# A change to a kernel

A Trainium2 kernel in Tile. Each change is traced through the code before it is run; then its result is given, and at the end why.

## The inputs

From the reference program:

~~~python
D_MODEL = 1024
BATCH = 1
SEQ = 1024
DEPTH = 1
CHUNK = 64
D_SSM = D_MODEL // 2
SSM_GROUP = 16
N_GROUPS = D_SSM // SSM_GROUP
STATE = 64
N_HEADS = 8
HEAD_DIM = 64
D_ATTN = N_HEADS * HEAD_DIM
D_IN = D_SSM + 3 * D_ATTN
D_FF = 4 * D_MODEL
Q_BLOCK = 128
EPS = 1e-6
DT_MIN = 1e-3
DT_MAX = 1e-1
kernel_name = "hybrid_s5_stickbreaking_gated_block"
_drawn_inputs = setup_inputs
def setup_inputs(seed: int = 0) -> dict:
    key = jax.random.key(seed)
    ks = jax.random.split(key, 22)
    f32 = jnp.float32
    def nrm(k, shape, scale):
        return jax.random.normal(k, shape, f32) * scale
    x = nrm(ks[0], (BATCH, SEQ, D_MODEL), 1.0)
    norm_mix = 1.0 + nrm(ks[1], (DEPTH, D_MODEL), 0.02)
    w_in = nrm(ks[2], (DEPTH, D_MODEL, D_IN), D_MODEL ** -0.5)
    A_re = -0.5 + nrm(ks[3], (DEPTH, N_GROUPS, STATE), 0.01)
    A_im = jnp.pi * jnp.arange(STATE, dtype=f32) + nrm(ks[4], (DEPTH, N_GROUPS, STATE), 0.01)
    log_dt = jax.random.uniform(ks[5], (DEPTH, N_GROUPS), f32, math.log(DT_MIN), math.log(DT_MAX))
    B_re = nrm(ks[6], (DEPTH, N_GROUPS, STATE, SSM_GROUP), (2 * SSM_GROUP) ** -0.5)
    B_im = nrm(ks[7], (DEPTH, N_GROUPS, STATE, SSM_GROUP), (2 * SSM_GROUP) ** -0.5)
    C_re = nrm(ks[8], (DEPTH, N_GROUPS, SSM_GROUP, STATE), STATE ** -0.5)
    C_im = nrm(ks[9], (DEPTH, N_GROUPS, SSM_GROUP, STATE), STATE ** -0.5)
    D_skip = nrm(ks[10], (DEPTH, D_SSM), 1.0)
    w_glu = nrm(ks[11], (DEPTH, D_SSM, D_SSM), D_SSM ** -0.5)
    b_glu = nrm(ks[12], (DEPTH, D_SSM), 0.02)
    w_up_ssm = nrm(ks[13], (DEPTH, D_SSM, D_MODEL), D_SSM ** -0.5)
    w_up_attn = nrm(ks[14], (DEPTH, D_ATTN, D_MODEL), D_ATTN ** -0.5)
    w_gate = nrm(ks[15], (DEPTH, D_MODEL, 2 * D_MODEL), D_MODEL ** -0.5)
    b_gate = nrm(ks[16], (DEPTH, 2 * D_MODEL), 0.02)
    w_out = nrm(ks[17], (DEPTH, D_MODEL, D_MODEL), D_MODEL ** -0.5)
    norm_mlp = 1.0 + nrm(ks[18], (DEPTH, D_MODEL), 0.02)
    w_ff1 = nrm(ks[19], (DEPTH, D_MODEL, D_FF), D_MODEL ** -0.5)
    w_ff2 = nrm(ks[20], (DEPTH, D_FF, D_MODEL), D_FF ** -0.5)
    norm_final = 1.0 + nrm(ks[21], (D_MODEL,), 0.02)
    return {"x": x, "norm_mix": norm_mix, "w_in": w_in, "A_re": A_re, "A_im": A_im,
            "log_dt": log_dt, "B_re": B_re, "B_im": B_im, "C_re": C_re, "C_im": C_im,
            "D_skip": D_skip, "w_glu": w_glu, "b_glu": b_glu, "w_up_ssm": w_up_ssm,
            "w_up_attn": w_up_attn, "w_gate": w_gate, "b_gate": b_gate, "w_out": w_out,
            "norm_mlp": norm_mlp, "w_ff1": w_ff1, "w_ff2": w_ff2, "norm_final": norm_final}
def setup_inputs(seed=0):
    import zlib
    import numpy as np
    out = dict(_drawn_inputs(seed))
    spreads = {}
    factors = {'norm_mix': 5.266,
     'A_re': 200.0,
     'A_im': 79.128,
     'log_dt': 81.368,
     'B_re': 157.36,
     'B_im': 155.744,
     'C_re': 155.568,
     'C_im': 160.472,
     'b_glu': 29.336,
     'b_gate': 8.0,
     'norm_mlp': 3.335,
     'norm_final': 21.186}
    for name, (base, spread) in spreads.items():
        noise = np.random.default_rng([zlib.crc32(name.encode()), seed]).standard_normal(out[name].shape)
        drawn = base * np.exp(spread * noise) if base else spread * noise
        out[name] = __import__('jax').numpy.asarray(drawn.astype(out[name].dtype))
    for name, factor in factors.items():
        out[name] = (out[name] * factor).astype(out[name].dtype)
    return out
~~~

## The kernel

This version passes the check below. Parts that the changes do not touch are left out, as marked.

~~~python
import math
from contextlib import ExitStack
import concourse.bass as bass
import concourse.tile as tile
from concourse import mybir
from concourse._compat import with_exitstack
F32 = mybir.dt.float32
F32R = mybir.dt.float32r
BF16 = mybir.dt.bfloat16
I32 = mybir.dt.int32
AF = mybir.ActivationFunctionType
ALU = mybir.AluOpType
PSUM = bass.MemoryType.PSUM
P = 128
T = 1024
D = 1024
KB = D // P
TB = T // P
NH = 8
GP = 16
L = 8
EPS = 1e-6
MASKED = -1.0e30
MAGIC = 12582912.0
GATES = list(range(16))
PLAIN = 1
BEFORE_Y = 18
SUMS_EACH = 3
BESIDE_Y = 4
LOADS = [(2, 3), (6, 0)]
ONACT = ()
TLO = (0, 1, 2, 3)
TTAG = ("raw", "q", "raw", "q")
ADDG = (1,)
SUMG = (3, 5, 6, 7)
SQA = (0, 2, 3, 4, 6)
LOV = (3,)
BETWEEN = ["", "", "", "", "0", "1", "2", "3"]
WOV = ()
WOR = ["raw", "raw", "raw", "q", "raw", "q", "raw", "q"]
WOA = (0, 1)
WOAT = (5, 6)
MGG = ()
LAGS = (6, 7)
SLOTS = {"raw": 2, "w": 6, "q": 3, "h": 8, "a": 24, "e": 6, "t": 2}
BANKS = {"mm": 2, "z": 3, "tr": 2, "av": 1}
@with_exitstack
def layer_kernel(ctx: ExitStack, tc: tile.TileContext, a, out):
    nc = tc.nc
    V, G, S, PE = nc.vector, nc.gpsimd, nc.scalar, nc.tensor
    cp = ctx.enter_context(tc.tile_pool(name="const", bufs=1))
    sb = ctx.enter_context(tc.tile_pool(name="slots", bufs=1))
    pp = ctx.enter_context(tc.tile_pool(name="psum", bufs=1, space=PSUM))
    dp = ctx.enter_context(tc.tile_pool(name="dram", bufs=1, space=bass.MemoryType.DRAM))
    count = [0]
    def stored(x, queue):
        count[0] += 1
        d = dp.tile([P, 1024], F32, tag=f"dram{count[0]}", name=f"dram{count[0]}")
        queue.dma_start(d, x)
        return d
    def load(src, tag):
        x = slot(tag)
        nc.sync.dma_start(x, src)
        return x
    def slot(tag, dtype=F32, cols=1024):
        count[0] += 1
        return sb.tile([P, cols], dtype, tag=tag, bufs=SLOTS[tag], name=f"{tag}{count[0]}")
    def bank(tag, dtype=F32):
        count[0] += 1
        return pp.tile([P, 512], dtype, tag=tag, bufs=BANKS[tag], name=f"{tag}{count[0]}")
    def f32(x):
        return x.bitcast(F32)
    iext = cp.tile([P, 15, 16], F32, name="iext")
    G.memset(iext, 0.0)
    G.affine_select(out=iext[:, 0:8, :].rearrange("p a b -> p (a b)"),
                    in_=iext[:, 0:8, :].rearrange("p a b -> p (a b)"),
                    compare_op=ALU.not_equal, fill=1.0, base=0, pattern=[[-1, P]], channel_multiplier=1)
    iflat = iext.rearrange("p a b -> p (a b)")
    ident = iflat[:, 0:P]
    identb = cp.tile([P, P], BF16, name="identb")
    V.tensor_copy(identb, ident)
    maskb = cp.tile([P, P], BF16, name="maskb")
    G.memset(maskb, 0.0)
    G.affine_select(out=maskb, in_=maskb, compare_op=ALU.is_gt, fill=MASKED, base=0, pattern=[[-1, P]],
                    channel_multiplier=1)
    vec = cp.tile([P, 36], F32, name="vec")
    ones = cp.tile([P, 1], F32, name="ones")
    V.memset(ones, 1.0)
    S.activation(ones, ones, AF.Sqrt)
    def load_w(src, tag="w"):
        return split_w(load(src, "raw"), tag)
    def split_w(raw, tag="w"):
        hi, lo = slot(tag, F32R), slot(tag, F32R)
        S.activation(hi, raw, AF.Copy)
        G.tensor_tensor(lo, raw, f32(hi), op=ALU.subtract)
        return hi, lo
    def ts(o, x, s1, op0, s2=None, op1=None, eng=None):
        if op1 is None:
            (eng or V).tensor_scalar(o, x, s1, None, op0=op0)
        else:
            (eng or V).tensor_scalar(o, x, s1, s2, op0=op0, op1=op1)
    def tt(o, x, y, op, eng=None):
        (eng or V).tensor_tensor(o, x, y, op=op)
    def stt(o, x, s, y, op0, op1):
        V.scalar_tensor_tensor(o, x, s, y, op0=op0, op1=op1)
    def mm3(ps, lh, rh, first, last, step=None):
        PE.matmul(ps, lhsT=lh[0], rhs=rh[0], start=first, stop=False)
        if step:
            step()
        PE.matmul(ps, lhsT=lh[0], rhs=rh[1], start=False, stop=False)
        if step:
            step()
        PE.matmul(ps, lhsT=lh[1], rhs=rh[0], start=False, stop=last)
    def at(x, *idx):
        return tuple(y[idx] for y in x)
    def project_T(wt, act, nkb, half, tag, off=0):
        ps = bank(tag)
        ht = slice(half * 512, half * 512 + 512)
        for kb in range(nkb):
            ws = slice(off + kb * P, off + kb * P + P)
            mm3(ps, at(wt, slice(None), ws), at(act[kb], slice(None), ht), kb == 0, kb == nkb - 1)
        return ps
    stat = cp.tile([P, 8, 8], F32, name="stat")
    def rstd_of(tb, n):
        ss, m, s, y, t = (stat[:, i, tb:tb + n] for i in range(5))
        V.tensor_scalar(m, ss, 1.0 / D, EPS, op0=ALU.mult, op1=ALU.add)
        S.activation(s, m, AF.Sqrt)
        V.reciprocal(y, s)
        V.tensor_tensor(t, y, y, op=ALU.mult)
        V.tensor_tensor(t, t, m, op=ALU.mult)
        V.tensor_scalar(t, t, -0.5, 1.5, op0=ALU.mult, op1=ALU.add)
        V.tensor_tensor(y, y, t, op=ALU.mult)
        return y
    def square_sum(nat, tb, junk, on_act):
        ss = stat[:, 0, tb:tb + 1]
        if on_act:
            S.activation(junk, nat, AF.Square, accum_out=ss)
        else:
            V.scalar_tensor_tensor(junk, nat, 1.0, nat, op0=ALU.mult, op1=ALU.mult, accum_out=ss)
    def normed(nat, tb, tag):
        ys = [slot(tag) for _ in nat]
        for i, (x, y) in enumerate(zip(nat, ys)):
            square_sum(x, tb + i, y, i == 0 or tb % 4 == 0)
        r = rstd_of(tb, len(nat))
        for i, (x, y) in enumerate(zip(nat, ys)):
            V.tensor_scalar(y, x, r[:, i:i + 1], None, op0=ALU.mult)
        return ys
    def transposed(ys, tb, write, pairs=((0, 1), (2, 3), (4, 5), (6, 7))):
        n = len(ys)
        for kbs in pairs:
            ps = bank("tr")
            for j in range(2):
                for i in range(n):
                    PE.transpose(ps[:, (n * j + i) * P:(n * j + i + 1) * P], ys[i][:, kbs[j] * P:(kbs[j] + 1) * P],
                                 ident)
            write(kbs, tb, [ps[:, j * n * P:(j + 1) * n * P] for j in range(2)])
    def gain(gcol, kb):
        return vec[:, gcol + kb:gcol + kb + 1]
    def split_into(dst, gcol):
        def write(kbs, tb, parts):
            for kb, pj in zip(kbs, parts):
                hi, lo = dst(kb, tb)
                S.activation(hi, pj, AF.Copy, scale=gain(gcol, kb))
                V.scalar_tensor_tensor(lo, pj, gain(gcol, kb), f32(hi), op0=ALU.mult, op1=ALU.subtract)
        return write
# ... lines 166 to 169 left out
    def load_in(n):
        for tb in range(len(xs), len(xs) + n):
            xs.append(load(a["x"][tb * P:(tb + 1) * P, :], "e" if tb < 6 else "t"))
    for n, m in LOADS:
        load_in(n)
        for j in range(len(raw_w), len(raw_w) + m):
            raw_w.append(load(a["wqkv"][4 * j], "raw" if j < 2 else "q"))
    nc.sync.dma_start(sm[:, 0:48], a["ssm_v"])
    last_norm = [None]
    def norm_in(tb):
        for i in range(2):
            square_sum(xs[tb + i], tb + i, slot("w"), tb + i in SQA)
        r = rstd_of(tb, 2)
        for i in range(2):
            last_norm[0] = V.tensor_scalar(xs[tb + i], xs[tb + i], r[:, i:i + 1], None, op0=ALU.mult)
    def turn_in(kb, tb, n):
        ps = bank(("tr", "tr", "z", "z", "av")[kb % 5])[:, 0:n * P]
        for i in range(n):
            PE.transpose(ps[:, i * P:(i + 1) * P], xs[tb + i][:, kb * P:(kb + 1) * P], ident)
        hi, lo = at(uT[kb], slice(None), slice(tb * P, (tb + n) * P))
        S.activation(hi, ps, AF.Copy, scale=gain(0, kb))
        V.scalar_tensor_tensor(lo, ps, gain(0, kb), f32(hi), op0=ALU.mult, op1=ALU.subtract)
    norm_in(0)
    w_of = [(slot("a", F32R), slot("a", F32R)) for _ in range(3)]
    for (hi, lo), x in zip(w_of, raw_w):
        S.activation(hi, x, AF.Copy)
    for o in range(0, 1024, 256):
        for (hi, lo), x in zip(w_of, raw_w):
            tt(lo[:, o:o + 256], x[:, o:o + 256], f32(hi[:, o:o + 256]), ALU.subtract, G)
    raw_w = w_of
    raws = [slot("q") for _ in range(3)]
    def raw_out(r, ps, half):
        S.activation(r[:, half * 512:half * 512 + 512], ps, AF.Copy)
    ps = [bank("mm"), bank("mm"), bank("z")]
    for tb in (0, 2):
# ... lines 205 to 207 left out
        for kb in range(KB):
            for p, wt in zip(ps, raw_w):
                ws = slice(kb * P, kb * P + P)
                mm3(p[:, tk], at(wt, slice(None), ws), at(uT[kb], slice(None), tk), kb == 0, kb == KB - 1)
        if tb == 0:
            norm_in(2)
    for r, p in zip(raws, ps):
        raw_out(r, p, 0)
    norm_in(4)
# ... lines 217 to 220 left out
    raw_of = {}
    for j, (r, wt) in enumerate(zip(raws, raw_w)):
        raw_out(r, project_T(wt, uT, KB, 1, "mm"), 1)
        raw_of[j, 0] = stored(r, nc.sync)
    nc.sync.dma_start(pk, a["ssm_bc"])
    gates = {}
    for m in GATES[0:PLAIN]:
        wt, g = load_w(a["wgate"][m], "a"), slot("raw")
        for half in range(2):
            ps = project_T(wt, uT, KB, half, "mm")
# ... lines 231 to 235 left out
    def small(n=1):
        i = nsm[0]
        nsm[0] += n
        x = sm[:, i * 16:(i + n) * 16]
        return x if n == 1 else x.rearrange("p (n c) -> p n c", n=n)
    with tc.issue_after(last_norm[0].ins):
        pv = small(3)
        lre, lim, ldt = pv[:, 0], pv[:, 1], pv[:, 2]
        def rounded(x, scale):
            n = small()
            ts(n, x, scale, ALU.mult)
            ts(n, n, MAGIC, ALU.add)
            ts(n, n, MAGIC, ALU.subtract)
            return n
        def horner(z, coef):
            q = small()
            ts(q, z, coef[-1], ALU.mult)
            for c in coef[-2::-1]:
                stt(q, q, c, z, ALU.add, ALU.mult)
            return q
        def exp_parts(x):
            xc = small()
            ts(xc, x, -88.0, ALU.max, 89.0, ALU.min)
            n = rounded(xc, 1.4426950408889634)
            r = small()
# ... lines 261 to 275 left out
        dt, _ = exp_parts(ldt)
# ... lines 277 to 293 left out
        cm1, st = small(), small()
# ... lines 295 to 303 left out
        def set_im(l, writer):
            writer(apm[:, l, 1])
            ts(apm[:, l, 0], apm[:, l, 1], -1.0, ALU.mult)
        set_im(0, lambda o: tt(o, er, st, ALU.mult))
        wi = apm[:, 0, 1]
        for l in range(1, 10):
# ... lines 310 to 312 left out
            tt(pr[l], t1, t2, ALU.subtract)
            set_im(l, lambda o: stt(o, ar, 2.0, ai, ALU.mult, ALU.mult))
        den, cfr, cfi = small(), small(), small()
        tt(t1, lre, lre, ALU.mult)
# ... lines 317 to 340 left out
    def bc(x, q, n):
        return x[:, q * 4:q * 4 + 4].unsqueeze(2).unsqueeze(3).to_broadcast([P, 4, n, 16])
    def tmps(n, second):
        w = 4 * n * 16
        o = 512 if second else 0
        return [tmp[:, o + i * w:o + (i + 1) * w].rearrange("p (g n c) -> p g n c", g=4, n=n) for i in range(2)]
    def cmul(dr, di, sr, si, ar, ai, n, conj):
        ta, tb = tmps(n, conj)
        tt(ta, sr, ar, ALU.mult)
        tt(tb, si, ai, ALU.mult)
        tt(dr, ta, tb, ALU.add if conj else ALU.subtract)
        tt(ta, si, ar, ALU.mult)
        tt(tb, sr, ai, ALU.mult)
        tt(di, ta, tb, ALU.subtract if conj else ALU.add)
    aqs = []
    for q in range(4):
# ... lines 357 to 361 left out
        for l in range(3):
            n = 1 << l
            src, dst = slice(8 - n, 8), slice(8 - 2 * n, 8 - n)
            cmul(av[:, 0, :, dst], av[:, 1, :, dst], av[:, 0, :, src], av[:, 1, :, src],
                 bc(pr[l], q, n), bc(apm[:, l, 1], q, n), n, False)
        aqs.append(aq.rearrange("p (r g x) -> p r g x", r=2, g=4))
    for q in range(4):
        gq = slice(q * 4, q * 4 + 4)
        cq = slot("raw")
        cv = cq.rearrange("p (g r s c) -> p g r s c", r=2, g=4, s=L)
        cmul(cv[:, :, 0, 0:1], cv[:, :, 1, 0:1], c_re[:, gq].unsqueeze(2), c_im[:, gq].unsqueeze(2),
             bc(pr[0], q, 1), bc(apm[:, 0, 0], q, 1), 1, True)
        ts(cv[:, :, 1, 0:1], cv[:, :, 1, 0:1], -1.0, ALU.mult)
        for l in range(3):
            n = 1 << l
            src, dst = slice(0, n), slice(n, 2 * n)
            cmul(cv[:, :, 0, dst], cv[:, :, 1, dst], cv[:, :, 0, src], cv[:, :, 1, src],
                 bc(pr[l], q, n), bc(apm[:, l, 1], q, n), n, True)
        cst.append(stored(cq, nc.sync))
    def state_weights(q):
        bq = slot("e")
        for gh in range(2):
            ps = bank("tr")
            for i in range(2):
                for r in range(2):
                    j = i * 2 + r
                    PE.transpose(ps[:, j * P:(j + 1) * P], aqs[q][:, r, gh * 2 + i], ident)
            S.activation(bq[:, gh * 512:(gh + 1) * 512], ps, AF.Copy)
        bst.append(bq.rearrange("p (g r x) -> p g r x", g=4, r=2))
    cb2 = cbd.rearrange("p (g r x) -> p g r x", g=GP, r=2)
    kc = dsk
    def lag(i):
        g, r = i // 2, i % 2
        PE.matmul(lag_ps[:, g * 32:g * 32 + 32], lhsT=aqs[g // 4][:, r, g % 4], rhs=cb2[:, g, r],
                  start=r == 0, stop=r == 1)
# ... lines 397 to 399 left out
    for s in range(L):
        ps = bank("mm")
        for kb in range(KB):
            step = (lambda: lag(next(lags))) if s in LAGS else None
            mm3(ps, at(uT[kb], slice(None), slice(s, T, L)),
                at(wss[kb // 2], slice(None), slice((kb % 2) * 512, (kb % 2) * 512 + 512)), kb == 0, kb == KB - 1, step)
        for j in range(4):
            o = uq[j].rearrange("p (g s c) -> p s g c", g=8, s=L)[:, s]
# ... lines 408 to 413 left out
    for q in range(4):
        x = slot("t")
        for gh in range(2):
# ... lines 417 to 419 left out
            S.activation(x[:, gh * 512:(gh + 1) * 512], ps, AF.Copy)
        xq.append(stored(x, nc.sync))
        s = slot("e")
        sv = s.rearrange("p (r g k) -> p r g k", r=2, g=4)
        V.memset(sv[:, :, :, 0:1], 0.0)
        for r in range(2):
# ... lines 426 to 430 left out
            S.activation(sv[:, r, :, 1:P], ps.rearrange("p (g k) -> p g k", g=4)[:, :, 0:P - 1], AF.Copy)
        sq.append(s)
    lh, rh = slice(0, 512), slice(512, 1024)
    u_of = {n: [at(uT[k + 4 * (n > 1)], slice(None), rh if n == 3 else lh) for k in range(4)] for n in (1, 2, 3)}
    u_of.update({n: [None] * 4 for n in (4, 5, 6, 7)})
    def differences(k):
# ... lines 437 to 443 left out
        for n, x, tag in ((6, g[:, rh], "hwwa"), (7, f[:, rh], "hwwa"), (4, g[:, lh], "hwwq"), (5, f[:, lh], "")):
            if n == 5:
                hi, lo = at(uT[k], slice(None), rh)
            else:
                x2 = slot(tag[k], F32R)
# ... lines 449 to 452 left out
    def pipelined(items, ahead):
        for i in range(len(items) + ahead):
            if i < len(items):
                items[i][0]()
            if i >= ahead:
                items[i - ahead][1]()
                yield
    def projected(blocks):
        st = {}
        src = [a["wgate"][p] if j == "g" else a["wqkv"][4 * j + p] for j, p in blocks]
        def keep(i):
            (j, p), r = blocks[i], st["r"][i]
            if j == "g":
                S.activation(r, r, AF.Sigmoid, bias=vec[:, 16 + p:17 + p])
                gates[p] = stored(r, nc.sync)
            else:
                raw_of[j, p] = stored(r, nc.sync)
        def operands(n):
            if n == 1:
                st["a"] = [load(x, "raw") for x in src]
            a11, a12, a21, a22 = (x[:, o] for x in st["a"] for o in (lh, rh))
            if n == 5:
                st["s"] = slot("a")
                tt(st["s"][:, lh], a21, a22, ALU.add, G if 5 in SUMG else V)
                tt(st["s"][:, rh], st["s"][:, lh], a11, ALU.subtract, G if 6 in SUMG else V)
            if "s" in st:
                s, t = st["s"][:, lh], st["s"][:, rh]
                if n == 7:
                    tt(s, a11, a21, ALU.subtract, G if 7 in SUMG else V)
                elif n == 3:
                    tt(t, a12, t, ALU.subtract, G if 3 in SUMG else V)
            x = a11 if n == 1 else a12 if n == 2 else a22 if n == 4 else s if n in (5, 7) else t
            w = slot("a", F32R)
            S.activation(w[:, lh], x, AF.Copy)
            tt(w[:, rh], x, f32(w[:, lh]), ALU.subtract, V if n in LOV else G)
            st[n] = w
        def product(n):
            ps, w = bank("mm"), st[n]
            for kb in range(4):
                ks = slice(kb * P, kb * P + P)
                mm3(ps, (w[:, lh][:, ks], w[:, rh][:, ks]), u_of[n][kb], kb == 0, kb == 3)
            if n == 1:
                st["r"] = [slot("a"), slot("a")]
            (c11, c12), (c21, c22) = ((r[:, lh], r[:, rh]) for r in st["r"])
            if n == 1:
                S.activation(c21, ps, AF.Copy)
            elif n == 2:
                tt(c11, ps, c21, ALU.add)
            elif n == 5:
                S.activation(c22, ps, AF.Copy)
            elif n == 6:
                tt(c12, ps, c21, ALU.add)
            elif n == 7:
                tt(c21, ps, c12, ALU.add)
                tt(c12, c12, c22, ALU.add, G if 0 in ADDG else V)
                tt(c22, c22, c21, ALU.add, G if 1 in ADDG else V)
            elif n == 3:
                tt(c12, ps, c12, ALU.add)
                keep(0)
            elif n == 4:
                tt(c21, ps, c21, ALU.add)
                keep(1)
        return [(lambda n=n: operands(n), lambda n=n: product(n)) for n in (1, 2, 5, 6, 7, 3, 4)]
    for k in (3, 0, 1, 2):
        differences(k)
    def prefix_sums():
        for l, first in [(l, (2 << l) - 1) for l in range(7)] + [(l, (3 << l) - 1) for l in range(5, -1, -1)]:
            n = (P - 1 - first) // (2 << l) + 1
            gap = 2 << l
            for q in range(4):
                sv = sq[q].rearrange("p (r g k) -> p r g k", r=2, g=4)
                dst = sv[:, :, :, first:first + (n - 1) * gap + 1:gap]
                src0 = first - (1 << l)
                src = sv[:, :, :, src0:src0 + (n - 1) * gap + 1:gap]
                ta, tb = (tree[q % 2][:, i * 8 * n:(i + 1) * 8 * n].rearrange("p (r g k) -> p r g k", r=2, g=4)
# ... lines 528 to 535 left out
    def ssm_y(q):
        c, x, tq = load(cst[q], "h"), load(xq[q], "h"), slot("h")
        tv = tq.rearrange("p (g t c) -> p t g c", g=8, t=L)
        for tb in range(2):
# ... lines 540 to 563 left out
        S.activation(w, w, AF.Sigmoid, scale=2.0 * math.sqrt(2.0 / math.pi) * 0.044715)
# ... lines 565 to 567 left out
        for th in range(2):
# ... lines 569 to 571 left out
            S.activation(rv[:, th * 4:th * 4 + 4], ps.rearrange("p (t k) -> p t k", t=4), AF.Copy)
        yT.append(stored(r, nc.sync))
    rest = [(j, p) for p in range(1, 4) for j in range(3)] + [("g", m) for m in GATES[PLAIN:]]
    fill = pipelined([x for i in range(0, len(rest), 2) for x in projected(rest[i:i + 2])], 2)
    left = len(rest) // 2 * 7 - BEFORE_Y - 4 * BESIDE_Y
    tree = [slot("t"), slot("t")]
    sums = prefix_sums()
    for n in range(BEFORE_Y):
        next(fill)
        for _ in range(SUMS_EACH):
            next(sums, None)
    for _ in sums:
        pass
    for q in range(4):
        ssm_y(q)
        for _ in range(BESIDE_Y):
            next(fill)
    def split(x, tag):
        hi, lo = slot(tag, F32R), slot(tag, F32R)
        S.activation(hi, x, AF.Copy)
        V.tensor_tensor(lo, x, f32(hi), op=ALU.subtract)
        return hi, lo
    ya, heads, coming_in = [], {}, {}
    half_of = [slice(0, 64), slice(64, 128)]
    def head_in(p):
        coming_in[p] = [load(raw_of[j, p], tag) for j, tag in enumerate("hhq")]
    def converted(p):
        q, k, v = coming_in[p]
        vt = slot("h")
        for th in range(2):
            ps = bank("tr")
            for i in range(4):
                j = th * 4 + i
                PE.transpose(ps[:, i * P:(i + 1) * P], v[:, j * P:(j + 1) * P], ident)
            S.activation(vt[:, th * 512:(th + 1) * 512], ps, AF.Copy)
        heads[p] = q, k, vt
    def weights(p, i, ws):
        q, k, _ = heads[p]
# ... lines 610 to 614 left out
        for e in range(2):
            if nch == 1:
                x = slot("e")
                bf.append((x[:, 0:512], x[:, 512:1024]))
            else:
                bf.append((slot("e"), slot("e")))
        for j in range(nch):
            ks = slice(j * cw, (j + 1) * cw)
            last = j == nch - 1
            ps = [bank("z") for _ in range(2)]
            for e, rows in enumerate(half_of):
                PE.matmul(ps[e][:, 0:cw], lhsT=q[rows, it], rhs=k[rows, ks], start=True, stop=not last)
            if last:
# ... lines 628 to 634 left out
        for b, f in bf:
            fr = f[:, 0:wid][:, ::-1]
            V.tensor_tensor_scan(fr, fr, fr, 1.0, op0=ALU.mult, op1=ALU.bypass)
            tt(b[:, 0:wid - 1], b[:, 0:wid - 1], f[:, 1:wid], ALU.mult, V)
            ws.append(b)
        yield
    sums_of, turns = [None], [0, None]
    def attended(p, i, ws):
        vt = heads[p][2]
        wts = {}
        def turned(jp):
            blocks = [(j, e) for j in range(2 * jp, min(2 * jp + 2, i + 1)) for e in range(2)]
            ps = bank("tr")
            for n, (j, e) in enumerate(blocks):
                PE.transpose(ps[:, n * P:(n + 1) * P], ws[e][:, j * P:(j + 1) * P], ident)
            w = len(blocks) * P
            if turns[0] % 2 == 0:
                turns[1] = slot("t")
            wt = turns[1][:, turns[0] % 2 * 512:turns[0] % 2 * 512 + 512]
            turns[0] += 1
            S.activation(wt[:, 0:w], ps[:, 0:w], AF.Copy)
            wts[jp] = wt
        def product(jp):
            if jp == 0 and i % 4 == 0:
                sums_of[0] = bank("av")
            o, wt = sums_of[0][:, i % 4 * P:(i % 4 + 1) * P], wts[jp]
            for n, j in enumerate(range(2 * jp, min(2 * jp + 2, i + 1))):
                for e, rows in enumerate(half_of):
                    PE.matmul(o[rows], lhsT=vt[:, j * P + e * 64:j * P + e * 64 + 64],
                              rhs=wt[:, (2 * n + e) * P:(2 * n + e + 1) * P], start=j == 0, stop=j == i)
            if jp == i // 2 and i % 4 == 3:
                if i == 3:
                    ya.append(slot("q"))
                S.activation(ya[p][:, i // 4 * 512:i // 4 * 512 + 512], sums_of[0], AF.Copy)
                if p < 3 and i == 7:
                    ya[p] = stored(ya[p], nc.sync)
        return [(lambda jp=jp: turned(jp), lambda jp=jp: product(jp)) for jp in range(i // 2 + 1)]
    units = [(p, i) for p in range(4) for i in range(TB)]
    head_in(0)
    converted(0)
    ws = []
    for _ in weights(0, 0, ws):
        pass
    late = None
    for k, (p, i) in enumerate(units):
        if i == 4 and p < 3:
            head_in(p + 1)
        if i == 7 and p < 3:
            converted(p + 1)
        ws_next = []
        coming = weights(*units[k + 1], ws_next) if k + 1 < len(units) else iter(())
        next(coming, None)
        steps = attended(p, i, ws)
        here = left * (k + 1) // len(units) - left * k // len(units)
        for n, (turned, product) in enumerate(steps):
            turned()
            for _ in range(here * (n + 1) // len(steps) - here * n // len(steps)):
                next(fill, None)
            if late:
                late()
            late = product
            next(coming, None)
        for _ in coming:
# ... lines 698 to 700 left out
    for _ in fill:
        pass
    def gated(fb, y, wup, m, tag):
        if fb % 2 == 0:
            ups[0] = load_w(a[wup][fb // 2])
        g, o = load(gates[m], "q"), slot(tag)
        for half in range(2):
            ht = slice(half * 512, half * 512 + 512)
            pu = project_T(ups[0], y, 4, half, "z", off=(fb % 2) * 512)
            tt(o[:, ht], pu, g[:, ht], ALU.mult)
        return o
    ups = [None]
    yT = [load(y, "a") for y in yT]
    ysp = [split(x, "a") for x in yT]
    sig = []
    for m in range(4):
# ... lines 717 to 719 left out
        for half in range(2):
            ht = slice(half * 512, half * 512 + 512)
            ps = project_T(wt, ysp, 4, half, "mm", off=(m % 2) * 512)
            S.activation(o[:, ht], ps, AF.Sigmoid, bias=vec[:, 32 + m:33 + m])
        sig.append(o)
    ys = []
    for m in range(4):
        tt(sig[m], sig[m], yT[m], ALU.mult)
        ys.append(split(sig[m], "h"))
    yap = [split(load(x, "t") if p < 3 else x, "a") for p, x in enumerate(ya)]
    m1 = [gated(fb, ys, "wups", fb, "e" if fb < 4 else "a") for fb in range(KB)]
    wo, mg = [], []
    def load_wo(kb):
        raw = load(a["wout"][kb], WOR[kb])
        wo.append([slot("a" if kb in WOA else "w", F32R), slot("a", F32R)])
        for fh, x in enumerate(wo[kb]):
            y = raw[:, fh * 512:fh * 512 + 512]
            S.activation(x[:, 0:512], y, AF.Copy)
            tt(x[:, 512:1024], y, f32(x[:, 0:512]), ALU.subtract, V if kb in WOV else G)
    for fb in range(KB):
        o = gated(fb, yap, "wupa", KB + fb, "q")
        tt(o, o, m1[fb], ALU.add, G if fb in MGG else V)
        mg.append([])
        for half, tag in ((0, "eeeeeett"[fb]), (1, "a")):
            x, y = slot(tag, F32R), o[:, half * 512:half * 512 + 512]
            S.activation(x[:, 0:512], y, AF.Copy)
            tt(x[:, 512:1024], y, f32(x[:, 0:512]), ALU.subtract)
            mg[fb].append(x)
        for _ in range(WOAT.count(fb)):
            load_wo(len(wo))
    hs = []
    while len(wo) < KB:
        load_wo(len(wo))
    def load_x(tb, tag):
        x = slot(tag)
        nc.sync.dma_start(x, a["x"][tb * P:(tb + 1) * P, :])
        hs.append(x)
    def out_proj(tbs, steps={}, fhs=(0, 1), tags=("mm", "mm", "z", "z")):
        parts = [(tb, fh, bank(tag)) for (tb, fh), tag in zip([(tb, fh) for tb in tbs for fh in fhs], tags)]
        for kb in range(KB):
            for tb, fh, ps in parts:
                x, o, y = mg[kb][tb // 4], tb % 4 * P, wo[kb][fh]
                mm3(ps, (x[:, o:o + P], x[:, 512 + o:512 + o + P]), (y[:, 0:512], y[:, 512:1024]), kb == 0, kb == KB - 1)
            if kb in steps:
                steps[kb]()
        for tb, fh, ps in parts:
            o = hs[tb][:, fh * 512:fh * 512 + 512]
            tt(o, ps, o, ALU.add)
    NC = 16
    NS = 7
    cut = [slot("a" if kb < 6 else "h", F32R) for kb in range(KB)]
    b_of = {1: cut[0:4], 2: cut[4:8], 3: [], 4: [], 5: [], 6: [], 7: []}
    def halves(x, o, n=256):
        return x[:, o:o + n], x[:, 512 + o:512 + o + n]
    def first_half(tb):
        transposed(normed(hs[tb:tb + 2], tb, "q"), tb, split_into(lambda kb, t: halves(cut[kb], t * P), 8))
    def second_half(kbs, tb, parts):
        o, m = (tb - 4) * P, parts[0].shape[-1]
        k = kbs[0]
        if tb == 4:
            for i, n in enumerate((5, 7, 6, 3, 4)):
                b_of[n].append(slot("waaa"[k] if 5 * k + i < 16 else "te"[i % 2], F32R))
        f, t = slot("e"), slot("e")
        f4 = [f[:, i * m:i * m + m] for i in range(4)]
        t4 = [t[:, i * m:i * m + m] for i in range(4)]
        for i, j in ((0, k), (3, k + 4)):
            hi, lo = halves(cut[j], o, m)
            tt(f4[i], f32(hi), f32(lo), ALU.add, G)
        S.activation(f4[1], parts[0], AF.Copy, scale=gain(8, k))
        S.activation(f4[2], parts[1], AF.Copy, scale=gain(8, k + 4))
        tt(t[:, 0:2 * m], f[:, m:3 * m], f[:, 0:2 * m], ALU.subtract)
        tt(t4[2], f4[2], t4[0], ALU.subtract)
# ... lines 792 to 796 left out
    def load_ff1(c, j, tag=None):
        return load(a["wff1"][2 * c + j], tag or ("raw" if c % 2 == 0 else "e"))
    banks8 = ["z", "mm", "tr", "z", "mm", "tr", "z", "av"]
    nb = [0]
    def next_bank():
        nb[0] += 1
        return bank(banks8[nb[0] % 8])
    def ff1(c, raw, tag="q"):
        st = {}
        eng = V if c < 2 else G
        def sum_a(n):
            k1 = raw[0]
            a11, a12 = k1[:, lh], k1[:, rh]
            if n in (1, 2):
                return a11 if n == 1 else a12
            a21, a22 = raw[1][:, lh], raw[1][:, rh]
            if n == 4:
                return a22
# ... lines 815 to 817 left out
            if n == 5:
                tt(s, a21, a22, ALU.add, eng)
                tt(t, s, a11, ALU.subtract, eng)
            elif n == 7:
                tt(s, a11, a21, ALU.subtract, eng)
            elif n == 3:
                tt(t, a12, t, ALU.subtract, eng)
            return {5: s, 6: t, 7: s, 3: t}[n]
        def square(x, i):
            stt(x, x, 0.0, x, ALU.max, ALU.mult)
            hid[c][i] = stored(x, nc.scalar)
        def parts(n, tag="a"):
            x = sum_a(n)
            w = slot(tag, F32R)
            S.activation(w[:, lh], x, AF.Copy)
            tt(w[:, rh], x, f32(w[:, lh]), ALU.subtract, V if n in (1, 4) or c < 2 else G)
            st[n] = w
        def begin(n, tag_ps=None):
            st["ps", n] = bank(tag_ps) if tag_ps else next_bank()
        def step(n, kb):
            w, y = st[n], b_of[n][kb]
            ks = slice(kb * P, kb * P + P)
            mm3(st["ps", n], (w[:, lh][:, ks], w[:, rh][:, ks]), (y[:, lh], y[:, rh]), kb == 0, kb == 3)
        def finish(n):
# ... lines 842 to 844 left out
            if n == 5:
                st["r"].append(slot("q"))
            r1, r2 = st["r"][0], st["r"][-1]
            c11, c21, c12, c22 = r1[:, lh], r1[:, rh], r2[:, lh], r2[:, rh]
            if n == 1:
                S.activation(c11, ps, AF.Copy)
                S.activation(c21, ps, AF.Copy)
            elif n == 2:
                tt(c11, ps, c11, ALU.add)
            elif n == 5:
                S.activation(c22, ps, AF.Copy)
            elif n == 6:
                tt(c12, ps, c21, ALU.add)
            elif n == 7:
                tt(c21, ps, c12, ALU.add)
                tt(c12, c12, c22, ALU.add)
                tt(c22, c22, c21, ALU.add)
            elif n == 3:
                tt(c12, ps, c12, ALU.add)
                square(r2, 1)
            elif n == 4:
                tt(c21, ps, c21, ALU.add)
                square(r1, 0)
        def product(n, tag_ps=None):
            begin(n, tag_ps)
            for kb in range(4):
                step(n, kb)
            finish(n)
        return parts, product, begin, step, finish
    hid = [[None, None] for _ in range(NC)]
    for tb in range(6):
        load_x(tb, "h")
    ys = {}
    def rest():
        ys[4] = normed(hs[4:6], 4, "q")
        load_x(6, "a")
        load_x(7, "a")
    def second(tb, *ks):
        return lambda: transposed(ys[tb], tb, second_half, [(k, k + 4) for k in ks])
    out_proj((0, 1))
    out_proj((2, 3), {2: lambda: first_half(0)})
    f1 = [ff1(0, [load_ff1(0, j, "raw") for j in range(2)], "a")]
    out_proj((4, 5), {2: lambda: first_half(2)})
    for n, tag in ((1, "t"), (2, "t"), (5, "q"), (6, "e")):
        f1[0][0](n, tag)
    out_proj((6, 7), {0: rest}, (0,))
    raws = [load_ff1(1, 0, "w")]
    f1.append(ff1(1, raws, "a"))
    def more():
        second(4, 3)()
        for n in (1, 2):
            f1[1][0](n)
    out_proj((6, 7), {0: second(4, 0), 3: second(4, 1), 5: second(4, 2), 7: more}, (1,), ("z", "z"))
    ys[6] = normed(hs[6:8], 6, "q")
    f1[0][0](7)
    second(6, 0, 1)()
    second(6, 2, 3)()
    for c in range(2):
        for n in (1, 2):
            f1[c][1](n, ("mm", "z")[n - 1])
    raws.append(load_ff1(1, 1))
    for n, tag in ((5, "mm"), (6, "z"), (7, "z")):
        f1[0][2](n, tag)
    for kb in range(4):
        for n in (5, 6, 7):
            f1[0][3](n, kb)
    for n in (5, 6, 7):
        f1[0][4](n)
    def ff1_item(c, n):
        def operands():
            if c == len(f1):
                f1.append(ff1(c, [load_ff1(c, j) for j in range(2)]))
            f1[c][0](n)
        return operands, lambda: f1[c][1](n)
    for _ in pipelined([ff1_item(c, n) for c in range(NC) for n in ((3, 4), (5, 6, 7, 3, 4), (1, 2, 5, 6, 7, 3, 4))[min(c, 2)]], 2):
        pass
    def split_half(x, n, tag, eng):
        if n == 512:
            o = slot(tag, F32R)
            hi, lo = o[:, lh], o[:, rh]
        else:
            hi, lo = slot(tag, F32R), slot(tag, F32R)
        S.activation(hi, x, AF.Copy)
        eng.tensor_tensor(lo, x, f32(hi), op=ALU.subtract)
        return hi, lo
    accs = {n: [slot("a"), slot("a")] for n in (1, 5, 6)}
    def acc_of(n, r):
        if n in accs:
            return accs[n][r // 2][:, (r % 2) * 512:(r % 2) * 512 + 512]
        return {2: hs[r][:, lh], 3: hs[r][:, rh], 4: hs[4 + r][:, lh], 7: hs[4 + r][:, rh]}[n]
    def ff2(first, parts):
        sts = [{} for _ in parts]
        def sums(n, st, nk, qa, qb):
            a11, a12, a21, a22 = qa
            b11, b12, b21, b22 = qb
            if n == 5:
                x = [slot("raw" if nk == 2 else "q") for _ in range(2)]
                y = [slot("t") for _ in range(2)] if nk == 2 else x
                st["s"], st["t"] = (i[:, 0:nk * 512] for i in x)
                st["s3"], st["t3"] = (i[:, 1024 - nk * 512:] for i in y)
            if n in (1, 2):
                return {1: (a11, b11), 2: (a12, b21)}[n]
            if n == 7:
                s, t = st["s3"], st["t3"]
                tt(s, a11, a21, ALU.subtract)
                tt(t, b22, b12, ALU.subtract, G)
                return s, t
            s, t = st["s"], st["t"]
            if n == 5:
                tt(s, a21, a22, ALU.add)
                tt(t, b12, b11, ALU.subtract, G)
                return s, t
            if n == 6:
                tt(s, s, a11, ALU.subtract)
                tt(t, b22, t, ALU.subtract, G)
                return s, t
            if n == 3:
                tt(s, a12, s, ALU.subtract)
                return s, b22
            tt(t, b21, t, ALU.subtract, G)
            return a22, t
        ops = {}
        def operands(n):
            ops[n] = []
            for st, (nk, qa, qb) in zip(sts, parts):
                x, y = sums(n, st, nk, qa, qb)
                xa, yb = split_half(x, nk * 512, "w", V), split_half(y, nk * 512, "e", G)
                ops[n] += [(xa, yb, k * 512) for k in range(nk)]
        def product(n):
            for r in range(4):
                ps = next_bank()
                for i, (xa, yb, o) in enumerate(ops[n]):
                    mm3(ps, at(xa, slice(None), slice(o + r * P, o + (r + 1) * P)),
                        at(yb, slice(None), slice(o, o + 512)), i == 0, i == len(ops[n]) - 1)
                o = acc_of(n, r)
                if first and n in accs:
                    S.activation(o, ps, AF.Copy)
                else:
                    tt(o, ps, o, ALU.add)
        return operands, product
    def load_ff2(g):
        at_a, at_b = [hid[2 * g + j // 2][j % 2] for j in (0, 2, 1, 3)], [a["wff2"][4 * g + j] for j in range(4)]
        qa, qb = [None] * 4, [None] * 4
        for i, j in ((2, 1), (3, 0), (0, 3), (1, 2)):
            qa[i] = load(at_a[i], "a")
            qb[j] = load(at_b[j], "a")
        parts = [(2, qa, qb)]
        if g == NS - 1:
            ha, hb = (load(hid[NC - 2][j], "a") for j in range(2))
            w1, w2 = (load(a["wff2"][4 * NS + j], "a") for j in range(2))
            parts.append((1, [ha[:, lh], ha[:, rh], hb[:, lh], hb[:, rh]], [w1[:, lh], w1[:, rh], w2[:, lh], w2[:, rh]]))
        return parts
    for r in range(4):
        tt(acc_of(4, r), acc_of(4, r), acc_of(7, r), ALU.subtract)
    groups = []
    def ff2_item(g, n):
        def operands():
            while len(groups) < min(g + 2, NS):
                k = len(groups)
                groups.append(ff2(k == 0, load_ff2(k)))
            groups[g][0](n)
        return operands, lambda: groups[g][1](n)
    gf = slot("q")
    nc.sync.dma_start(gf, a["gfin"].partition_broadcast(P))
    last, wt = [], []
    def sums_of_products():
        for r in range(4):
            p1, p5, p6 = (acc_of(n, r) for n in (1, 5, 6))
            tt(p6, p6, p1, ALU.add)
            tt(acc_of(2, r), acc_of(2, r), p1, ALU.add, G)
            tt(p5, p5, p6, ALU.add)
            tt(p6, p6, acc_of(7, r), ALU.add)
            tt(acc_of(7, r), acc_of(7, r), p5, ALU.add)
            tt(acc_of(3, r), acc_of(3, r), p5, ALU.add, G)
            tt(acc_of(4, r), acc_of(4, r), p6, ALU.add)
    def last_parts():
        res = [load(hid[NC - 1][j], "a") for j in range(2)]
        wt.extend(load_w(a["wff2"][4 * NS + 2 + j], "e") for j in range(2))
        last.extend(split_half(x, 1024, "a", V) for x in res)
    steps = [ff2_item(g, n) for g in range(NS) for n in ((5, 1, 6, 3, 7, 2, 4) if g < NS - 1 else (5, 1, 6, 7, 3, 4, 2))]
    steps.insert(-3, (lambda: None, sums_of_products))
    for _ in pipelined(steps + [(last_parts, lambda: None)], 2):
        pass
    def scaled(tb, o, sums):
        h = hs[tb]
        m, s, y, t = (stat[:, 4 + i, tb:tb + 1] for i in range(4))
        ts(m, sums[0], 1.0 / D, ALU.mult, EPS, ALU.add)
        for x in sums[1:]:
            stt(m, x, 1.0 / D, m, ALU.mult, ALU.add)
        S.activation(s, m, AF.Sqrt)
        V.reciprocal(y, s)
        stt(t, y, y, m, ALU.mult, ALU.mult)
        ts(t, t, -0.5, ALU.mult, 1.5, ALU.add)
        tt(y, y, t, ALU.mult)
        S.activation(o[:, lh], h[:, lh], AF.Copy, scale=y)
        if tb in ONACT:
            S.activation(o[:, rh], h[:, rh], AF.Copy, scale=y)
        else:
            stt(o[:, rh], h[:, rh], y, gf[:, rh], ALU.mult, ALU.mult)
        nc.sync.dma_start(out[tb * P:(tb + 1) * P, lh], o[:, lh])
        nc.sync.dma_start(out[tb * P:(tb + 1) * P, rh], o[:, rh])
    for tb in (0, 4, 1, 5, 2, 6, 3, 7):
        o = slot("a")
        h = hs[tb]
        sums = []
        for f0, f1 in ((0, 512), (512, 1024)) if tb != 7 else ((0, 512), (512, 768), (768, 1024)):
            ft = slice(f0, f1)
            ps = next_bank()[:, 0:f1 - f0]
            for j in range(2):
                mm3(ps, at(last[tb // 4], slice(None), slice(j * 512 + tb % 4 * P, j * 512 + tb % 4 * P + P)),
                    at(wt[j], slice(None), ft), j == 0, j == 1)
            tt(h[:, ft], ps, h[:, ft], ALU.add)
            sums.append(stat[:, len(sums), tb:tb + 1])
            S.activation(o[:, ft], h[:, ft], AF.Square, accum_out=sums[-1])
            if f0 == 0 or tb in ONACT:
                tt(h[:, ft], h[:, ft], gf[:, ft], ALU.mult, G)
        scaled(tb, o, sums)
def lay(np, i):
    c = np.ascontiguousarray
    def tiles(w):
        k, m = w.shape
        return c(w.reshape(k // P, P, m // P, P).transpose(2, 1, 0, 3).reshape(m // P, P, k))
    def tiles2(w):
        t = tiles(w)
        return c(t.reshape(t.shape[0] // 2, 2, P, t.shape[2]).transpose(0, 2, 1, 3).reshape(t.shape[0] // 2, P, -1))
    def cols(v):
        return v.reshape(-1, P).T
    def pair(v):
        return v.reshape(GP, 2, 64, -1).transpose(1, 2, 0, 3).reshape(P, -1)
    w_in, w2 = i["w_in"][0], i["w_ff2"][0]
    ldt = np.broadcast_to(i["log_dt"][0][:, None], (32, 64))
    return {
        "x": c(i["x"][0]),
        "vec": c(np.concatenate([cols(i["norm_mix"][0]), cols(i["norm_mlp"][0]), cols(i["b_gate"][0]),
                                 cols(i["b_glu"][0])], 1)),
        "gfin": c(i["norm_final"].reshape(1, D)),
        "dskip": c(i["D_skip"][0].reshape(1, 512)),
        "ssm_v": c(np.concatenate([pair(i["A_re"][0]), pair(i["A_im"][0]), pair(ldt)], 1)),
        "ssm_bc": c(np.concatenate([pair(i["B_re"][0]), pair(i["B_im"][0]),
                                    pair(i["C_re"][0].transpose(0, 2, 1)),
                                    pair(i["C_im"][0].transpose(0, 2, 1))], 1)),
        "wssm": c(w_in[:, 0:512].reshape(4, 2, P, 512).transpose(0, 2, 1, 3).reshape(4, P, 1024)),
        "wqkv": tiles(w_in[:, 512:]),
        "wgate": tiles(i["w_gate"][0]),
        "wglu": tiles2(i["w_glu"][0]),
        "wups": tiles2(i["w_up_ssm"][0]),
        "wupa": tiles2(i["w_up_attn"][0]),
        "wout": c(i["w_out"][0].reshape(KB, P, D)),
        "wff1": tiles(i["w_ff1"][0]),
        "wff2": c(np.concatenate([w2[0:28 * P].reshape(7, 2, 2, P, 2, 512).transpose(0, 1, 4, 3, 2, 5)
                                  .reshape(28, P, D), w2[28 * P:].reshape(4, P, D)], 0)),
    }
def kernel(**inputs):
    import numpy as np
    import concourse.bacc as bacc
    from concourse.bass_utils import run_bass_kernel_spmd
    arrays = lay(np, {k: np.asarray(v) for k, v in inputs.items()})
    nc = bacc.Bacc("TRN2", target_bir_lowering=False, num_devices=1)
    aps = {k: nc.dram_tensor(k, list(v.shape), mybir.dt.from_np(v.dtype), kind="ExternalInput").ap()
           for k, v in arrays.items()}
    out = nc.dram_tensor("out", [T, D], F32, kind="ExternalOutput").ap()
    with tile.TileContext(nc) as tc:
        layer_kernel(tc, aps, out)
    r = run_bass_kernel_spmd(nc, [arrays], core_ids=[0])
    return r.results[0]["out"].reshape(1, T, D)
~~~

## The check

Each version is built for the chip and then run in the instruction-level simulator with its race detector on. The run must end, and the outputs must be finite and agree with the reference within bounds. A version can fail by a data race, a semaphore race, a deadlock, NaN or inf, wrong values, a read of memory that it has not written, or a refusal by the build. The simulator fills memory that was never written with NaN and refuses most reads of bytes that still belong to an earlier tile. Tile gives a tile its slot at its first write; tiles of one tag take their slots in the order in which the code first writes them, while other ready work may be reordered; a deadlock over slots is found when the kernel is built.

## Change 1, to the kernel above

~~~diff
--- before.py
+++ after.py
@@ -928,27 +928,26 @@
         eng.tensor_tensor(lo, x, f32(hi), op=ALU.subtract)
         return hi, lo
     accs = {n: [slot("a"), slot("a")] for n in (1, 5, 6)}
+    for x in (x for n in accs for x in accs[n]):
+        G.memset(x[:, 0:1], 0.0)
     def acc_of(n, r):
         if n in accs:
             return accs[n][r // 2][:, (r % 2) * 512:(r % 2) * 512 + 512]
         return {2: hs[r][:, lh], 3: hs[r][:, rh], 4: hs[4 + r][:, lh], 7: hs[4 + r][:, rh]}[n]
     def ff2(first, parts):
-        sts = [{} for _ in parts]
-        def sums(n, st, nk, qa, qb):
+        sts, banks = [{} for _ in parts], {}
+        def sums(n, st, nk, qa, qb, tag):
             a11, a12, a21, a22 = qa
             b11, b12, b21, b22 = qb
             if n == 5:
-                x = [slot("raw" if nk == 2 else "q") for _ in range(2)]
-                y = [slot("t") for _ in range(2)] if nk == 2 else x
-                st["s"], st["t"] = (i[:, 0:nk * 512] for i in x)
-                st["s3"], st["t3"] = (i[:, 1024 - nk * 512:] for i in y)
+                x = [slot(tag) for _ in range(2)] if nk == 2 else [slot("q")] * 2
+                st["s"], st["t"] = x[0][:, 0:nk * 512], x[1][:, 1024 - nk * 512:]
             if n in (1, 2):
                 return {1: (a11, b11), 2: (a12, b21)}[n]
             if n == 7:
-                s, t = st["s3"], st["t3"]
-                tt(s, a11, a21, ALU.subtract)
-                tt(t, b22, b12, ALU.subtract, G)
-                return s, t
+                tt(a21, a11, a21, ALU.subtract)
+                tt(b12, b22, b12, ALU.subtract, G)
+                return a21, b12
             s, t = st["s"], st["t"]
             if n == 5:
                 tt(s, a21, a22, ALU.add)
@@ -964,46 +963,55 @@
             tt(t, b21, t, ALU.subtract, G)
             return a22, t
         ops = {}
-        def operands(n):
-            ops[n] = []
-            for st, (nk, qa, qb) in zip(sts, parts):
-                x, y = sums(n, st, nk, qa, qb)
-                xa, yb = split_half(x, nk * 512, "w", V), split_half(y, nk * 512, "e", G)
-                ops[n] += [(xa, yb, k * 512) for k in range(nk)]
-        def product(n):
-            for r in range(4):
-                ps = next_bank()
-                for i, (xa, yb, o) in enumerate(ops[n]):
+        def operands(n, k):
+            nk, qa, qb = parts[k]
+            x, y = sums(n, sts[k], nk, qa, qb, ("raw", "t")[k])
+            ops[n, k] = split_half(x, nk * 512, "w", V), split_half(y, nk * 512, "e", G)
+        def product(n, k):
+            xa, yb = ops[n, k]
+            if k == 0:
+                banks[n] = [next_bank() for _ in range(4)]
+            nk = parts[k][0]
+            for r, ps in enumerate(banks[n]):
+                for i in range(nk):
+                    o = i * 512
                     mm3(ps, at(xa, slice(None), slice(o + r * P, o + (r + 1) * P)),
-                        at(yb, slice(None), slice(o, o + 512)), i == 0, i == len(ops[n]) - 1)
-                o = acc_of(n, r)
-                if first and n in accs:
-                    S.activation(o, ps, AF.Copy)
-                else:
-                    tt(o, ps, o, ALU.add)
+                        at(yb, slice(None), slice(o, o + 512)), k == 0 and i == 0, k == len(parts) - 1 and i == nk - 1)
+                if k == len(parts) - 1:
+                    o = acc_of(n, r)
+                    if first and n in accs:
+                        S.activation(o, ps, AF.Copy)
+                    else:
+                        tt(o, ps, o, ALU.add)
         return operands, product
-    def load_ff2(g):
-        at_a, at_b = [hid[2 * g + j // 2][j % 2] for j in (0, 2, 1, 3)], [a["wff2"][4 * g + j] for j in range(4)]
-        qa, qb = [None] * 4, [None] * 4
-        for i, j in ((2, 1), (3, 0), (0, 3), (1, 2)):
-            qa[i] = load(at_a[i], "a")
-            qb[j] = load(at_b[j], "a")
-        parts = [(2, qa, qb)]
-        if g == NS - 1:
+    def load_ff2(gs):
+        srcs, parts = [], []
+        for g in gs:
+            parts.append((2, [None] * 4, [None] * 4))
+            srcs.append(([hid[2 * g + j // 2][j % 2] for j in (0, 2, 1, 3)], [a["wff2"][4 * g + j] for j in range(4)]))
+        for (i, j) in ((2, 1), (3, 0), (0, 3), (1, 2)):
+            for (_, qa, qb), (at_a, at_b) in zip(parts, srcs):
+                qa[i] = load(at_a[i], "a")
+                qb[j] = load(at_b[j], "a")
+        if gs[-1] == NS - 1:
             ha, hb = (load(hid[NC - 2][j], "a") for j in range(2))
             w1, w2 = (load(a["wff2"][4 * NS + j], "a") for j in range(2))
             parts.append((1, [ha[:, lh], ha[:, rh], hb[:, lh], hb[:, rh]], [w1[:, lh], w1[:, rh], w2[:, lh], w2[:, rh]]))
         return parts
     for r in range(4):
         tt(acc_of(4, r), acc_of(4, r), acc_of(7, r), ALU.subtract)
+    teams = [(0, 1), (2, 3), (4, 5), (6,)]
     groups = []
-    def ff2_item(g, n):
+    def come(g):
+        if len(groups) == g < len(teams):
+            groups.append(ff2(g == 0, load_ff2(teams[g])))
+    def ff2_item(g, n, k):
         def operands():
-            while len(groups) < min(g + 2, NS):
-                k = len(groups)
-                groups.append(ff2(k == 0, load_ff2(k)))
-            groups[g][0](n)
-        return operands, lambda: groups[g][1](n)
+            come(g)
+            groups[g][0](n, k)
+            if n == 7 and k == 1:
+                come(g + 1)
+        return operands, lambda: groups[g][1](n, k)
     gf = slot("q")
     nc.sync.dma_start(gf, a["gfin"].partition_broadcast(P))
     last, wt = [], []
@@ -1021,8 +1029,8 @@
         res = [load(hid[NC - 1][j], "a") for j in range(2)]
         wt.extend(load_w(a["wff2"][4 * NS + 2 + j], "e") for j in range(2))
         last.extend(split_half(x, 1024, "a", V) for x in res)
-    steps = [ff2_item(g, n) for g in range(NS) for n in ((5, 1, 6, 3, 7, 2, 4) if g < NS - 1 else (5, 1, 6, 7, 3, 4, 2))]
-    steps.insert(-3, (lambda: None, sums_of_products))
+    steps = [ff2_item(g, n, k) for g in range(len(teams)) for n in (5, 1, 6, 7, 3, 4, 2) for k in range(2)]
+    steps.insert(-6, (lambda: None, sums_of_products))
     for _ in pipelined(steps + [(last_parts, lambda: None)], 2):
         pass
     def scaled(tb, o, sums):
~~~

### Trace

1. The diff in order.
 - A `G.memset(x[:, 0:1], 0.0)` on each of the six `accs` tiles (tag "a").
 - `ff2` gains a `banks` dict. `sums` takes a tag, drops `s3`/`t3`, and n = 7 writes `a21` and `b12` in place.
 - `operands` and `product` are split by part k, and four PSUM banks are held over k = 0 and k = 1.
 - `load_ff2` takes a team of groups (16 "a" tiles, or 12 for the last).
 - `teams`, `come` and `ff2_item(g, n, k)` replace the look-ahead.
 - `steps` covers teams, n and k, and the insertion moves from -3 to -6.

2. Memset of `accs`. The tiles are F32 `slot("a")` in SBUF, so a GpSimd write is legal. It gives each tile its slot ahead of the team loads. Does any read see unwritten columns? For `first and n in accs`, `S.activation(o, ps, AF.Copy)` writes 512 columns for each r = 0..3, filling both halves of both tiles before any `tt(o, ps, o, ALU.add)`. Column 0 is written twice, by G then S; this is a tracked write-after-write on one tile, for which Tile adds the semaphore. The generator binds `n` and `x` properly.

3. Count of tag "a" (24 slots). Living: `hs[6]`, `hs[7]` = 2, `accs` = 6, team 0 = 2 parts x 8 = 16. Total 24, exactly full. The ff1 tiles and `cut` have their last readers in code already emitted, so they drain.

4. Does the load of team 1 block something that must come first? The items run 0:(5,0) 1:(5,1) 2:(1,0) 3:(1,1) 4:(6,0) 5:(6,1) 6:(7,0) 7:(7,1). At trip 7 `come(1)` emits 16 loads, and only then comes product 5, that is (6,1), the first real write of `accs[6]`. Without the memset those two tiles would queue behind loads needing slots of team 0. With it they already own slots, so that cycle is absent.

5. Slots for those 16 loads, in order (a21,b12) x2, (a22,b11) x2, (a11,b22) x2, (a12,b21) x2. After the operands of n = 7, team 0 has finished with a21, b12, a11 and b11: 8 slots. n = 3 ends b22 (2), n = 4 ends a22 (2), n = 2 ends a12 and b21 (4). Total 16. The operands for 3, 4 and 2 need only old tiles, "raw"/"t" sums and w/e slots, none of which waits on a new load. The sync queue carries nothing that team 0 still needs. Team 1's (5,0) and (5,1) need the first eight loads, which fit the first eight freed slots. No cycle.

6. The last team `(6,)`: 8 tiles plus `ha, hb, w1, w2` = 12, below 16. `come(4)` tests `4 == 4 < 4`, false. `hid` indices reach 2*6+1 = 13, then 14 by `NC - 2` and 15 in `last_parts`. Every K block is present once. `parts` has two entries in each team, so k in range(2) is valid throughout.

7. In-place n = 7: `tt(a21, a11, a21, ALU.subtract)` and `tt(b12, b22, b12, ALU.subtract, G)`. Is an old a21 or b12 wanted later? Order (5,1,6,7,3,4,2): 5 reads a21, a22, b12, b11; 1 reads a11, b11; 6 reads s, a11, b22, t; 3 reads a12, s, b22; 4 reads b21, t, a22; 2 reads a12, b21. Neither is read after 7. The formulas equal the old s3 and t3. Input and output coincide element for element, and `tensor_tensor` has no two-port mode according to the Trainium skill's VectorE page, so no half overtakes another. For nk = 1, `a21` is `hb[:, lh]` and `a22` is `hb[:, rh]`: disjoint.

8. Tiles of the sums. k = 0: two "raw", k = 1: two "t", with `1024 - 2*512 = 0`, so full width. Last team k = 1: `[slot("q")] * 2` is one tile, s in 0:512 and t in 512:1024, disjoint. "raw" has 2 slots: team 1's n = 5 waits for team 0's n = 3 and 4 operands, emitted earlier. "t" likewise; its former F32R occupants end with ff1. "q": `gf` plus one, of 3.

9. Operand slots w and e. Each nk = 2 item takes 2 w and 2 e; three items' operands precede the oldest product: 6 and 6, fitting 6. An nk = 1 item takes 1 and 1. `last_parts` asks four e while (2,0) holds 2 and (2,1) holds 1: 7 against 6. Is that a cycle? The last e tile waits for a release by (2,0) or (2,1), whose matmuls need their own operands and banks evacuated by earlier V work, not `wt`. PE has no prior instruction needing `wt`, so it resolves.

10. Banks. `banks[n] = [next_bank() for _ in range(4)]`; the cycle is z,mm,tr,z,mm,tr,z,av, with counts z 3, mm 2, tr 2, av 1. Any 8 consecutive banks use exactly those counts. Product (n,0) opens four and (n,1) closes them before the next (n',0) begins, so no more than four are open. Nothing else calls `next_bank` between, not even `sums_of_products`.

11. Flags. Start is `k == 0 and i == 0`; stop is `k == len(parts) - 1 and i == nk - 1`. For r = 0, full team: k=0 i=0 starts, k=0 i=1 and k=1 i=0 add, k=1 i=1 stops. Does another group's start clear bits in a held bank? The Trainium skill's PSUM page limits the clearing to the bank of the output, and each tile is its own bank. Evacuation follows the final matmul of that bank and targets it alone; PE moves to another bank, so the collision rule is met under Tile's dependencies.

12. Column indices: `o + r*P` for i = 0,1 lies in 0..1024 of a 1024-wide tile, and `slice(o, o+512)` likewise. With nk = 1, hi and lo are 512 wide and o = 0.

13. Accumulator algebra. There are 4*14 = 56 steps; insertion at -6 lands after (7,1) of the last team and before (3,0),(3,1),(4,0),(4,1),(2,0),(2,1). So p1, p5, p6 and p7 are complete when combined; 3, 4 and 2 are added later into their own regions. It is the same place as the old -3. Copy occurs only for team 0 by `g == 0`, once per n, at k = 1.

14. Closures: `ops[n, k]` is written by operands two items ahead of its product, under distinct keys within a team; each team has its own `ops`. `hid` stores predate all loads and are tracked DRAM tiles. Parts of `ff1` and `finish` are left out; the diff does not touch them.

15. Weighing. No step found a fault. The riskiest point is the full "a" pool with `come(g + 1)` ahead of product (6,1); the memset line gives the accumulators their slots beforehand, and the releases in step 5 follow without needing new loads. The next riskiest is the in-place a21/b12, closed by the order 5,1,6,7,3,4,2. The forecast is that the version passes, with residual doubt about slot order at the build.

Verdict before the run: it passes the check (chance of passing: 88 in 100).

### Result

The version passed the check. It also gave the right result on a Trainium2 chip.

## Why change 1 passed

A near version deadlocked:

~~~text
DeadlockException: Deadlock detected!
Tile tr1552_9496 (needed by I-9500, InstMatmult from kernel.py::107) is waiting for a slot of tag 'tr' of pool 'psum' (bufs=2); all of that tag's slots are held by tr1512_9315, tr1515_9318.
Tile w1568_9597 (needed by I-9599, InstActivation from kernel.py::927) is waiting for a slot of tag 'w' of pool 'slots' (bufs=6); all of that tag's slots are held by w1536_9414, w1537_9415, w1544_9451, w1545_9452, w1560_9561, w1561_9562.
[cut]
~~~

From that version to this one:

~~~diff
--- before.py
+++ after.py
@@ -929,4 +929,6 @@
         return hi, lo
     accs = {n: [slot("a"), slot("a")] for n in (1, 5, 6)}
+    for x in (x for n in accs for x in accs[n]):
+        G.memset(x[:, 0:1], 0.0)
     def acc_of(n, r):
         if n in accs:
~~~

The weak place is the "a" pool. `hs[6]` and `hs[7]` hold 2 of its 24 slots, team 0's loads 16 and the six `accs` tiles 6: exactly full. At the item n = 7, k = 1, `come(g + 1)` writes team 1's 16 "a" loads. Only afterwards does product (6,1) first write `accs[6]`.

The rule, given with the check, is that tiles of one tag take slots in the code's order of first writes. `G.memset(x[:, 0:1], 0.0)` makes the accumulators' first writes precede every team load, so product (6,1) needs no new slot.

Without that line, `accs[6]` stands behind all 16 loads. Two slots are spare and the operands up to n = 7 free eight, so the last loads need the operands of 3, 4 and 2. Those need "w" slots that unfinished products hold, and the products need PSUM banks, which empty only into `accs[6]`. The near version's message shows two links: a matmul waiting for a 'tr' bank, and an activation waiting for a 'w' slot with six held. The "a" link is likely in the cut part. The builder found this cycle, so that version gave no program.

In this version the loads drain as team 0's operands finish.

The trace in hindsight. Step 4 decided it: it placed `come(1)` before product (6,1) and named the memset as what keeps `accs[6]` out of the queue. Step 5's release count recounts correctly: 8 + 2 + 2 + 4 = 16. 

Step 3's claim that the ff1 tiles drain rests partly on left-out lines of `ff1` and `finish`. Step 7 cites a VectorE rule, though `b12` is written on GpSimd; the exact overlap of input and output covers that one. The pass settles the doubt about slot order at the build and the "e" excess of 7 against 6 in step 9.

To carry over. When prefetched loads share a tag with accumulators, list the tag's first writes in code order and check that no accumulator's first write stands behind loads whose slots are freed only after it.
